# A change to a kernel

A Trainium2 kernel in Tile. Each change is traced through the code before it is run; then its result is given, and at the end why.

## The inputs

From the reference program:

~~~python
D_MODEL = 1024
BATCH = 1
SEQ = 256
DEPTH = 2
GRID_W = 64
MEM_LEN = 256
HEAD_DIM = 64
Q_BLOCK = 128
ROPE_THETA = 10000.0
LN_EPS = 1e-5
RMS_EPS = 1e-6
NA_HEADS = 4
NA_ROWS = 8
NA_COLS = 16
GQA_HEADS = 8
GQA_KV_HEADS = 2
GQA_GROUP = GQA_HEADS // GQA_KV_HEADS
MLA_HEADS = 4
MLA_Q_RANK = 256
MLA_KV_RANK = 128
MLA_NOPE = 64
MLA_ROPE = 32
MLA_V = 64
N_BRANCH = 3
A_WIDTH = NA_HEADS * HEAD_DIM
B_WIDTH = GQA_HEADS * HEAD_DIM
C_WIDTH = MLA_HEADS * MLA_V
IN_SPLITS = (A_WIDTH, A_WIDTH, A_WIDTH,
             B_WIDTH, GQA_KV_HEADS * HEAD_DIM, GQA_KV_HEADS * HEAD_DIM,
             MLA_Q_RANK, MLA_KV_RANK, MLA_ROPE,
             N_BRANCH * D_MODEL)
IN_COLS = sum(IN_SPLITS)
MEM_HEADS = 4
MEM_HEAD_DIM = D_MODEL // MEM_HEADS
D_FF = ((8 * D_MODEL // 3 + 127) // 128) * 128
N_EXPERTS = 8
TOP_K = 2
N_DENSE = (DEPTH + 1) // 2
N_MOE = DEPTH // 2
ALPHA = (2 * DEPTH) ** 0.25
BETA = (8 * DEPTH) ** -0.25
ATT_HEADS = D_MODEL // HEAD_DIM
MAX_REACH = 2048
def setup_inputs(seed=0):
    out = dict(first_inputs(seed))
    for name, value in second_inputs(seed + 1).items():
        if name != "x":
            out[name + "_2"] = value
    return out
def setup_inputs(seed=0):
    import zlib
    import numpy as np
    out = dict(_drawn_inputs(seed))
    spreads = {}
    factors = {'na_rpb': 2.83,
     'gqa_q_norm': 8.0,
     'gqa_k_norm': 8.0,
     'mla_q_norm': 4.377,
     'mla_kv_norm': 3.814,
     'ssm_a_re_2': 200.0,
     'ssm_glu_b_2': 8.0,
     'ssm_a_im_2': 30.76,
     'ssm_log_dt_2': 34.648,
     'ssm_b_re_2': 42.792,
     'ssm_b_im_2': 42.856,
     'ssm_c_re_2': 43.44,
     'ssm_c_im_2': 42.568}
    for name, (base, spread) in spreads.items():
        noise = np.random.default_rng([zlib.crc32(name.encode()), seed]).standard_normal(out[name].shape)
        drawn = base * np.exp(spread * noise) if base else spread * noise
        out[name] = jnp.asarray(drawn.astype(out[name].dtype))
    for name, factor in factors.items():
        out[name] = (out[name] * factor).astype(out[name].dtype)
    return out
~~~

## The kernel

This version passes the check below. Parts that the changes do not touch are left out, as marked.

~~~python
import math
from contextlib import ExitStack, contextmanager, nullcontext
import numpy as np
import concourse.bass as bass
import concourse.tile as tile
from concourse import mybir
from concourse.bass import ds, ts
F32 = mybir.dt.float32
F32R = mybir.dt.float32r
I32 = mybir.dt.int32
BF16 = mybir.dt.bfloat16
AF = mybir.ActivationFunctionType
# ... lines 13 to 15 left out
P = 128
T = 256
D = 1024
DEPTH = 2
ALPHA = (2 * DEPTH) ** 0.25
LN_EPS = 1e-5
RMS_EPS = 1e-6
D_FF = 2816
NE = 8
NEG = -1e30
RAW, WHL, LNF = 6, 4, 2
QB = "naqk"
# ... lines 28 to 35 stand in the diff
SPW = 4
EO = True
V0, V1, V2, V3 = (0, 512), (512, 512), (512, 256), (768, 256)
# ... lines 39 to 45 stand in the diff
XR, RR = 4, 2
ER, EX, EL, EY = 3, 1, 5, 24
EARLY = ([(0, i) for i in range(4, 9)] + [(ER, i) for i in range(5)] + [(EL, 0), (EL, 1)],
         [(EX, 16), (EX, 17), (0, EY)])
def AFF(nc):
    return nc.gpsimd
def ROTE(nc):
    return nc.vector
def NRM(nc):
    return nc.vector
HT = 128
# ... lines 57 to 64 left out
        self.at = [(x, k) for x in xs for k in range(x[0].shape[1])]
# ... lines 66 to 73 left out
class Net:
    def __init__(self, ctx, tc, I):
        self.tc, self.nc, self.I = tc, tc.nc, I
        nc = self.nc
        E = ctx.enter_context
        self.const = E(tc.tile_pool(name="const", bufs=1))
        self.rawpool, self.rawat = E(tc.tile_pool(name="raw", bufs=RAW)), dict(tag="raw")
        self.wh = E(tc.tile_pool(name="wh", bufs=WHL))
        self.wl = E(tc.tile_pool(name="wl", bufs=WHL))
        self.keep = E(tc.tile_pool(name="keep", bufs=1))
        self.act = None
        self.sm = E(tc.tile_pool(name="sm", bufs=2))
# ... lines 86 to 90 left out
        self.after = None
        self.step = None
        self.ring, self.ringat = None, -1
        self.cst = {}
        for n in ("ident", "pp"):
# ... lines 96 to 98 left out
        self.ident = self.cst["ident"]
        self.pp = self.cst["pp"]
    @contextmanager
    def phase(self, name):
        with self.tc.tile_pool(name=name, bufs=1, reuse_waits="tile") as p:
# ... lines 104 to 106 left out
    def mmps(self, name="ps", tag="ps"):
        return self.pm.tile([P, 512], F32, tag=tag, name=name, bufs={"ps": 3, "sc": 2, "pv": 1}[tag])
    def tps(self, name="tp"):
        return self.pt.tile([P, 512], F32, tag="tp", name=name)
    def bcast(self, row, n, tag, bufs=1):
        t = self.keep.tile([P, n], F32, tag=tag, name=tag, bufs=bufs)
        self.rowload(t, row)
        return t
    def rsqrt(self, out, var, n, eps, scale=1.0):
        v = self.nc.vector
        ve = self.sm.tile([P, n], F32, tag="rs_v", name="rs_v", bufs=3)
        t = self.sm.tile([P, n], F32, tag="rs_t", name="rs_t", bufs=3)
        v.tensor_scalar(ve, var, scale, eps, op0=ALU.mult, op1=ALU.add)
# ... lines 120 to 122 left out
        for _ in range(3):
# ... lines 124 to 130 left out
    def fetch(self, src, name="w"):
        k, n = src.shape
        raw = None
# ... lines 134 to 140 left out
        self.fetched = self.nc.sync.dma_start(raw, src.rearrange("(k p) c -> p k c", p=P))
        return raw
    def wtile(self, src, name="w"):
        nc = self.nc
        k, n = src.shape
        kb = k // P
        raw = self.ready.pop((src.tensor.name, src.offset), None)
        if raw is None:
            raw = self.fetch(src, name)
        self.turn += 1
        sub = nc.vector
        after = None
        if self.spare or self.share and self.turn % self.share == 0:
            sub, after = nc.gpsimd, self.after if self.spare else None
            self.spare = max(0, self.spare - 1)
        queue = self.tc.issue_after(after.ins) if after else nullcontext()
# ... lines 157 to 160 left out
        else:
            step = max(1, 1024 // n)
            parts = [(raw[:, a:min(kb, a + step)], a, min(kb, a + step)) for a in range(0, kb, step)]
        for r, a, b in parts:
            nc.scalar.copy(H[:, a:b], r)
            with queue:
                sub.tensor_tensor(L[:, a:b], r, H[:, a:b].bitcast(F32), op=ALU.subtract)
        return H, L
    def split(self, src, H, L, scale=None):
        nc = self.nc
        if scale is None:
            ins = nc.scalar.copy(H, src)
            nc.vector.tensor_tensor(L, src, H.bitcast(F32), op=ALU.subtract)
        else:
            ins = nc.scalar.activation(H, src, AF.Copy, scale=scale)
            nc.vector.scalar_tensor_tensor(L, src, scale, H.bitcast(F32), op0=ALU.mult, op1=ALU.subtract)
        return ins
    def mm3(self, ps, sH, sL, mH, mL, first, last, skip=False):
        mm = self.nc.tensor.matmul
        mm(ps, sH, mH, start=first, stop=False, skip_group_check=skip)
        mm(ps, sL, mH, start=False, stop=False, skip_group_check=skip)
        mm(ps, sH, mL, start=False, stop=last, skip_group_check=skip)
    def xT(self, kb, tag, bufs=1):
        pool = self.act
        if tag == "x":
            pool, bufs = self.keep, 2
# ... lines 187 to 189 left out
    def lin_tok(self, x, w, c0, n, evac, name="w", tag="ps", lag=False):
        xH, xL = x[0], x[1]
        kb = w.shape[0] // P
        steps = list(range(0, kb, 2))
        ps = [self.mmps(tag=tag) for _ in range(2)]
        tail = steps[-WHL:] if lag else []
        late = []
        def go(h, a, H, L):
            for k in range(a, min(kb, a + 2)):
                self.mm3(ps[h][:, :n], xH[:, k, ts(h, P)], xL[:, k, ts(h, P)], H[:, k - a], L[:, k - a],
                         k == 0, k == kb - 1)
        for a in steps:
            H, L = self.wtile(w[a * P:min(kb, a + 2) * P, c0:c0 + n], name)
            go(0, a, H, L)
            if a in tail:
                late.append((1, a, H, L))
            else:
                go(1, a, H, L)
        if lag:
            evac(0, ps[0][:, :n])
        for q in late:
            go(*q)
        for h in range(1 if lag else 0, 2):
            evac(h, ps[h][:, :n])
    def lin_tok_pair(self, x, w, evac):
        for c in range(2):
            self.lin_tok(x, w, 512 * c, 512, evac(c), name="wpo", tag=("ps", "sc")[c], lag=(c == 1))
    def lin_feat(self, x, w, c0, n, evac, name="w", tag="ps"):
        for c in range(0, n, 2 * P):
            ps = self.mmps(tag=tag)
            self.feat_mm(x, w, c0 + c, [ps[:, ts(i, T)] for i in range(2)], name, bank=True)
            for i in range(2):
                evac(c // P + i, ps[:, ts(i, T)])
    def feat_mm(self, x, w, c0, outs, name="w", bank=False):
        n = len(outs) - 1
        kb = w.shape[0] // P
        for a in range(0, kb, 4):
            b = min(kb, a + 4)
            H, L = self.wtile(w[a * P:b * P, c0:c0 + P * len(outs)], name)
# ... lines 229 to 232 left out
    def transpose_to(self, src, x, k0, half, nblk, gcol=None, bcol=None, scale=None):
        nc = self.nc
        xH, xL = x
        for a in range(0, nblk, 4):
            b = min(nblk, a + 4)
            tp = self.tps()
            for k in range(a, b):
                nc.tensor.transpose(tp[:, ts(k - a, P)], src[:, ts(k, P)], self.ident)
            dst = slice(k0 + a, k0 + b)
            hh, ll = xH[:, dst, ts(half, P)], xL[:, dst, ts(half, P)]
            src3 = tp[:, :(b - a) * P].rearrange("p (k t) -> p k t", t=P)
            if gcol is None:
                self.split(src3, hh, ll, scale)
# ... lines 246 to 248 left out
            else:
                for k in range(a, b):
                    g, o = gcol[:, k:k + 1], bcol[:, k:k + 1]
                    f = src3[:, k - a]
                    if a == 0:
                        nc.scalar.activation(f, f, AF.Identity, scale=g, bias=o)
# ... lines 255 to 260 left out
    def ln_stats(self, r, st=None):
        v = self.nc.vector
        mv = self.sm.tile([P, 2], F32, tag="ln_mv", name="ln_mv")
        rs = self.sm.tile([P, 1], F32, tag="ln_rs", name="ln_rs")
        nb = self.sm.tile([P, 1], F32, tag="ln_nb", name="ln_nb")
        if st is None:
            st = self.sm.tile([P, 2, 6], F32, tag="ln_st", name="ln_st")
# ... lines 268 to 272 left out
    def ln_scale(self, r, rs, nb):
        for c in range(2):
            self.nc.scalar.activation(r[:, ts(c, 512)], r[:, ts(c, 512)], AF.Identity, scale=rs, bias=nb)
    def layer_norm(self, r, idx, half, x):
        _, rs, nb = self.ln_stats(r)
# ... lines 278 to 285 left out
    def affine_now(self, rs, idx, hs):
        for c in range(2):
            sl = ts(c, 512)
            with self.tc.issue_after(self.fetched.ins):
                g = self.bcast(self.I["lng"][idx, sl], 512, "lngt")
                b = self.bcast(self.I["lnb"][idx, sl], 512, "lnbt")
# ... lines 292 to 294 left out
    def rowload(self, t, row):
        src = bass.AP(tensor=row.tensor, offset=row.offset, ap=[[0, P], [1, t.shape[-1]]])
        self.nc.sync.dma_start(t, src)
    def rtile(self):
        return self.keep.tile([P, D], F32, tag="rt", name="rt", bufs=2)
    def new_h(self):
        return [self.keep.tile([P, D], F32, tag=f"h{t}", name=f"h{t}", bufs=1) for t in range(2)]
    def embed(self):
# ... lines 303 to 305 left out
        rs = [self.rtile(), self.rtile()]
# ... lines 307 to 311 left out
    def residual_sum(self, x, w, mid=None):
        r = [self.rtile(), self.rtile()]
# ... lines 314 to 318 left out
        for c in range(2):
            self.lin_tok(x, w, c * 512, 512, evac(c), name="wres", lag=(c == 1))
# ... lines 321 to 331 left out
        ps = self.mmps("sc", "sc")
# ... lines 333 to 337 left out
    def att_probs(self, ps, scale, bias=None, pr=None):
        nc, v = self.nc, self.nc.vector
        if pr is None:
            pr = self.act.tile([P, 2, T], F32, tag="pr", name="pr", bufs=4)
        mx = self.sm.tile([P, 2], F32, tag="mx", name="mx", bufs=4)
        ng = self.sm.tile([P, 2], F32, tag="ng", name="ng", bufs=4)
        sm = self.sm.tile([P, 2], F32, tag="sm", name="sm", bufs=4)
        src = ps.rearrange("p (i k) -> p i k", k=T)
        if bias is not None:
            for i in range(2):
                v.tensor_tensor_reduce(pr[:, i], src[:, i], bias[:, i], scale, -3e38, op0=ALU.add, op1=ALU.max,
                                       accum_out=mx[:, i:i + 1])
            src, scale = pr, 1.0
        else:
            v.tensor_reduce(mx, src, axis=AX.X, op=ALU.max)
        v.tensor_scalar(ng, mx, -scale, None, op0=ALU.mult)
        for i in range(2):
            nc.scalar.activation(pr[:, i], src[:, i], AF.Exp, scale=scale, bias=ng[:, i:i + 1],
                                 accum_out=sm[:, i:i + 1])
        v.reciprocal(sm, sm)
        for i in range(2):
            NRM(nc).tensor_scalar(pr[:, i], pr[:, i], sm[:, i:i + 1], None, op0=ALU.mult)
        return pr
    def att_pT(self, pr, parts=None):
        nc = self.nc
        tp = self.tps()
        for t in range(2):
            for kb in range(2):
                nc.tensor.transpose(tp[:, kb * T + t * P:kb * T + t * P + P], pr[:, t, ts(kb, P)], self.ident)
        tp = tp.rearrange("p (k q) -> p k q", q=T)
        if parts:
            pT = [self.act.tile([P, 2, T], F32R, tag=n, name=n, bufs=4) for n in parts]
            self.split(tp, *pT)
        else:
            pT = self.act.tile([P, 2, T], F32, tag="pT", name="pT", bufs=4)
            nc.scalar.copy(pT, tp)
        return pT
    def att_pv(self, vs, pTs):
        ps = self.mmps("pv", "pv")
        for i in range(2):
            o = ps[64 * i:64 * i + 64, :T]
            for kb in range(2):
                self.nc.tensor.matmul(o, vs[i][kb], pTs[i][:, kb], start=kb == 0, stop=kb == 1, skip_group_check=True)
        return ps[:, :T]
    def rope(self, dst, src, cos, sin, half, tmp):
        v = self.nc.vector
        n = src.shape[1]
        c = cos.unsqueeze(1).to_broadcast([P, n, half])
        s = sin.unsqueeze(1).to_broadcast([P, n, half])
        a, b = src[:, :, :half], src[:, :, half:]
        t1, t2 = tmp[:, 0], tmp[:, 1]
        v.tensor_tensor(t1, a, s, op=ALU.mult)
        v.tensor_tensor(t2, b, s, op=ALU.mult)
        v.tensor_tensor(dst[:, :, :half], a, c, op=ALU.mult)
        v.tensor_tensor(dst[:, :, half:], b, c, op=ALU.mult)
        v.tensor_tensor(dst[:, :, :half], dst[:, :, :half], t2, op=ALU.subtract)
        v.tensor_tensor(dst[:, :, half:], dst[:, :, half:], t1, op=ALU.add)
# ... lines 395 to 399 left out
    def hybrid(self, x, l):
        nc, v, act = self.nc, self.nc.vector, self.act
        I = self.I
# ... lines 403 to 408 left out
        gn = self.sm.tile([P, 2, 64], F32, tag="gqan", name="gqan", bufs=1)
        for i, n in enumerate(("gqa_q_norm", "gqa_k_norm")):
            row = I[n][l]
            nc.sync.dma_start(gn[:, i], bass.AP(tensor=row.tensor, offset=row.offset, ap=[[0, P], [1, 64]]))
        z = [act.tile([P, 1440], F32, tag=f"z{t}", name=f"z{t}") for t in range(2)]
        def ev(c0, n):
            def f(t, ps):
                if n > 256:
                    nc.scalar.copy(z[t][:, c0:c0 + n // 2], ps[:, :n // 2])
                    nc.vector.tensor_copy(z[t][:, c0 + n // 2:c0 + n], ps[:, n // 2:])
                else:
                    nc.scalar.copy(z[t][:, c0:c0 + n], ps)
            return f
        self.lin_tok(x, w, 1536, 416, ev(1024, 416), name="wc")
        self.settle()
        cx = self.xT(3, "cx")
        for t in range(2):
            cz = z[t][:, 1024:1408]
            ss = self.sm.tile([P, 2], F32, tag="css", name="css")
            rr = self.sm.tile([P, 2], F32, tag="crr", name="crr")
            sq = act.tile([P, 256], F32, tag="scrA", name="csq")
            nc.scalar.activation(sq, cz[:, :256], AF.Square, scale=1.0 / 16, accum_out=ss[:, 0:1])
            nc.scalar.activation(sq[:, :128], cz[:, 256:], AF.Square, scale=128 ** -0.5, accum_out=ss[:, 1:2])
# ... lines 432 to 436 left out
        qkT = act.tile([P, 4, T], F32, tag="naqk", name="naqk")
        self.lin_feat(x, w, 0, 512, lambda b, ps: nc.scalar.mul(qkT[:, b], ps, 0.125 if b < 2 else 1.0), name="wna")
# ... lines 439 to 441 left out
        def ev_q(t, ps):
            nc.scalar.copy(qc[t], ps.rearrange("p (h d) -> p h d", d=96))
        def ev_kv(t, ps):
            p4 = ps.rearrange("p (h c d) -> p h c d", c=2, d=64)
            nc.scalar.copy(kc[t][:, :, :64], p4[:, :, 0])
            nc.vector.tensor_copy(vc[t], p4[:, :, 1])
        self.lin_tok((cx[0][:, :2], cx[1][:, :2]), I["mla_w_uq"][l], 0, 384, ev_q, name="wuq")
        self.lin_tok((cx[0][:, 2:], cx[1][:, 2:]), I["mla_w_ukv"][l], 0, 512, ev_kv, name="wukv")
        qcT = act.tile([96, 4, T], F32, tag="qcT", name="qcT")
        kcT = act.tile([96, 4, T], F32, tag="kcT", name="kcT")
        for t in range(2):
            tmp = act.tile([P, 2, 5, 16], F32, tag="scrC", name="ctmp")
# ... lines 454 to 457 left out
            for src, dst in ((qc[t], qcT), (kc[t], kcT)):
                tp = self.tps()
# ... lines 460 to 462 left out
        self.lin_tok(x, w, 512, 512, ev(0, 512), name="wb")
        self.lin_tok(x, w, 1024, 512, ev(512, 512), name="wb")
        yT = self.xT(8, "x")
        def attend(pairs, y0, scale, bias=None):
            def finish(b, hs, pTs):
                o = self.att_pv([vv for _, _, vv in hs], pTs)
                self.split(o, yT[0][:, y0 + b], yT[1][:, y0 + b])
            for b, hs in enumerate(pairs):
                pTs = []
                for i, (q, k, _) in enumerate(hs):
                    pr = None
                    if bias is not None:
                        pr = act.tile([P, 2, T], F32, tag="pr", name="nab", bufs=4)
                        nc.sync.dma_start(pr, bias[2 * b + i].rearrange("(t q) k -> q t k", q=P))
                    pTs.append(self.att_pT(self.att_probs(self.att_scores([q], [k]), scale, pr, pr)))
                finish(b, hs, pTs)
# ... lines 479 to 482 left out
        na = [[(qkT[64 * i:64 * i + 64, b], qkT[64 * i:64 * i + 64, 2 + b], hv(za, 2 * b + i)) for i in range(2)]
# ... lines 484 to 487 left out
        for t in range(2):
            qk = z[t][:, 256:896].rearrange("p (h d) -> p h d", d=64)
            sq = act.tile([P, 10, 64], F32, tag="scrA", name="gsq")
            ss = self.sm.tile([P, 10], F32, tag="gss", name="gss")
            rr = self.sm.tile([P, 10], F32, tag="grr", name="grr")
            nc.scalar.activation(sq, qk, AF.Square)
            v.tensor_reduce(ss, sq, axis=AX.X, op=ALU.add)
            self.rsqrt(rr, ss, 10, RMS_EPS, 1.0 / 64)
            v.tensor_tensor(sq, qk, rr.unsqueeze(2).to_broadcast([P, 10, 64]), op=ALU.mult)
            v.tensor_tensor(sq[:, :8], sq[:, :8], gn[:, 0:1].to_broadcast([P, 8, 64]), op=ALU.mult)
            v.tensor_tensor(sq[:, 8:], sq[:, 8:], gn[:, 1:2].to_broadcast([P, 2, 64]), op=ALU.mult)
            qr = qk
            tmp = act.tile([P, 2, 10, 32], F32, tag="scrC", name="gtmp")
            self.rope(qr, sq, cosb[:, t], sinb[:, t], 32, tmp)
            tp = self.tps()
            for b in range(4):
                nc.tensor.transpose(tp[:, ts(b, P)], qr[:, 2 * b:2 * b + 2, :].rearrange("p h d -> p (h d)"), self.ident)
            nc.scalar.copy(qb[:, :, ts(t, P)], tp.rearrange("p (b q) -> p b q", q=P))
            tp = self.tps()
            nc.tensor.transpose(tp[:, :P], qr[:, 8:10, :].rearrange("p h d -> p (h d)"), self.ident)
            nc.scalar.copy(kb[:, ts(t, P)], tp[:, :P])
# ... lines 509 to 516 left out
        def gates(br, c):
            for t in range(2):
                gt[br, c, t] = act.tile([P, 512], F32, tag=f"gt{t}", name=f"gt{t}", bufs=3)
            self.lin_tok(x, w, 1952 + 1024 * br + 512 * c, 512,
                         lambda t, ps: nc.scalar.activation(gt[br, c, t], ps, AF.Tanh, scale=0.5), name="wg")
        def project(br, nm, k0, kn, c):
# ... lines 523 to 529 left out
            self.lin_tok((yT[0][:, k0:k0 + kn], yT[1][:, k0:k0 + kn]), I[nm][l], 512 * c, 512, ev_p, name="wp")
        branches = (("w_proj_a", 0, 2), ("w_proj_b", 2, 4), ("w_proj_c", 6, 2))
        todo = [(br, c) for br in BRO for c in range(2)]
        def more(n):
            for _ in range(n):
# ... lines 535 to 537 left out
        mg.extend((self.rtile(), self.rtile()))
        for br in BRO:
# ... lines 540 to 542 left out
            for c in range(2):
                project(br, nm, k0, kn, c)
                if br == BRO[2]:
                    for t in range(2):
                        self.transpose_to(mg[t][:, ts(c, 512)], mx, 4 * c, t, 4, scale=0.5)
                more(1)
        return mx
    def mem_x(self, tag):
        x = self.xT(8, tag)
        self.mem = self.act
        m = self.act.tile([P, 2, D], F32, tag="mraw", name="mraw")
# ... lines 554 to 563 left out
    def memory_v(self, l, memx, c0, n):
        if c0 == 0:
            self.vm = [self.act.tile([P, 2, D], F32R, tag="vm" + q, name="vm" + q) for q in "hl"]
        vm = self.vm
        self.lin_tok(memx, self.I["mem_wkv"][l], D + c0, n,
                     lambda t, ps: self.split(ps, *(a[:, t, c0:c0 + n] for a in vm)), name="wmv")
# ... lines 570 to 577 left out
    def memory_attention(self, x, l, memx):
        nc, act = self.nc, self.act
        I = self.I
        self.fill(memx, l, FILL[l][0], SP[0])
        q = [self.mem.tile([P, 8, T], F32R, tag="mraw", name="qmh"), act.tile([P, 8, T], F32R, tag="qml", name="qml")]
        self.lin_feat(x, I["mem_wq"][l], 0, D, lambda b, ps: self.split(ps, q[0][:, b], q[1][:, b]), name="wmq")
        self.settle()
        yT = self.xT(8, "x")
        pTs = []
        for h in range(4):
# ... lines 588 to 593 left out
            pTs.append(self.att_pT(self.att_probs(ps, 1.0 / 16), ("pTh", "pTl")))
        self.fill(memx, l, FILL[l][1])
        for h in range(4):
            ps = self.mmps("pv", "pv")
            for j in range(2):
                for kb in range(2):
                    vs = [a[:, kb, h * 256 + j * P:h * 256 + j * P + P] for a in self.vm]
                    self.mm3(ps[:, ts(j, T)], *vs, pTs[h][0][:, kb], pTs[h][1][:, kb], kb == 0, kb == 1)
            self.split(ps.rearrange("p (j q) -> p j q", q=T), yT[0][:, 2 * h:2 * h + 2], yT[1][:, 2 * h:2 * h + 2])
        return yT
    def ffn(self, x, l):
# ... lines 605 to 607 left out
        for c in range(11):
# ... lines 609 to 611 left out
            for j, ps in enumerate(pss):
                s = self.sm.tile([P, T], F32, tag="sil", name="sil", bufs=2)
# ... lines 614 to 619 left out
    def moe_setup(self, idx):
# ... lines 621 to 631 left out
        for i, c in enumerate((C_LNG, C_LNB)):
            col = self.pp[:, c + 8 * idx:c + 8 * idx + 8].unsqueeze(2).to_broadcast([P, 8, NE])
            v.tensor_tensor(self.rgb[:, :, i], rr, col, op=ALU.mult)
        ps = self.mmps("rsum", "pv")
# ... lines 636 to 640 left out
    def prefetch(self, part):
        nc, act = self.nc, self.act
        if part == 0:
# ... lines 644 to 649 left out
            room += [[self.keep.tile([P, 512], F32, tag=n, name="early") for n in ("lngt", "lnbt")]]
            room += [[self.sm.tile([P, 512], F32, tag="lnf", name="early", bufs=LNF) for _ in range(2)]]
# ... lines 652 to 654 left out
        at = [(c + d, a) for c in range(0, 2560, 512) for d in (0, D_FF) for a in range(0, 8, 2)]
        for (e, i), t in zip(EARLY[part], room):
            c0, a = at[i]
            src = self.I["moe_w_gu"][0, e][a * P:(a + 2) * P, c0:c0 + 512]
            if isinstance(t, list):
                t = [u.unsqueeze(1) for u in t]
                for k in range(2):
                    nc.sync.dma_start(t[k][:, 0], src[k * P:k * P + P])
            else:
                t = t.rearrange("p (k c) -> p k c", k=2)
                nc.sync.dma_start(t, src.rearrange("(k p) c -> p k c", p=P))
            self.ready[src.tensor.name, src.offset] = t
    def logits(self, r, c):
# ... lines 668 to 672 left out
        for t in range(2):
# ... lines 674 to 676 left out
            tp = self.tps()
            for k in range(4):
                nc.tensor.transpose(tp[:, ts(k, P)], r[t][:, ts(a + k, P)], self.ident)
            nc.scalar.copy(f[:, a:a + 4], tp.rearrange("p (k q) -> p k q", q=P))
# ... lines 681 to 684 left out
    def route(self, r):
# ... lines 686 to 693 left out
        for t in range(2):
            rs, nb = self.stats[t]
            c = self.sm.tile([P, NE], F32, tag="rlc", name="rlc")
# ... lines 697 to 701 left out
        other, own = lg.unsqueeze(2).to_broadcast(s4), lg.unsqueeze(3).to_broadcast(s4)
# ... lines 703 to 705 left out
        v.tensor_tensor(c3, c3, self.cst["tri"].unsqueeze(1).to_broadcast([P, 2, 2 * NE * NE]), op=ALU.mult)
# ... lines 707 to 712 left out
        ps = self.mmps("pos", "pv")
        up, on = self.cst["upper16"], self.cst["ones16"]
# ... lines 715 to 725 left out
    def gates(self):
# ... lines 727 to 732 left out
        v.tensor_tensor(self.gate, lg, mx.unsqueeze(2).to_broadcast(sh), op=ALU.subtract)
# ... lines 734 to 737 left out
        v.tensor_tensor(self.gate, self.gate, mx.unsqueeze(2).to_broadcast(sh), op=ALU.mult)
# ... lines 739 to 746 left out
    def experts(self, acc, base, pairs):
# ... lines 748 to 753 left out
        for e0 in pairs:
# ... lines 755 to 759 left out
            for f in range(8):
                ps = self.tps("xg")
# ... lines 762 to 768 left out
                nc.scalar.activation(o, o, AF.Identity, scale=self.gcol[:, f:f + 1], bias=self.bcol[:, f:f + 1])
# ... lines 770 to 773 left out
    def expert(self, e, xg, pt, acc, first):
# ... lines 775 to 777 left out
        tp = self.tps("pT")
        ptf = pt.bitcast(F32)
        for t in range(2):
            nc.tensor.transpose(tp[:, ts(t, P)], ptf[:, t], self.ident)
        for t in range(2):
            mm(tp[:, 256:257], ptf[:, t], self.gate[:, t, e:e + 1], start=(t == 0), stop=(t == 1))
        ps_ = act.tile([P, 2, P], F32R, tag="pslot", name="pslot", bufs=2)
        nc.scalar.copy(ps_, tp[:, :256].rearrange("p (t s) -> p t s", s=P))
        gs = self.sm.tile([P, 1], F32, tag="gslot", name="gslot", bufs=2)
        v.tensor_copy(gs, tp[:, 256:257])
        hid = [act.tile([P, 22, P], F32R, tag=f"eh{q}", name=f"eh{q}") for q in "hl"]
        for c in range(6):
            n = min(512, D_FF - 512 * c)
            pa, pg = self.mmps("ea"), self.mmps("eg", "sc")
            for ps, c0 in ((pa, 512 * c), (pg, D_FF + 512 * c)):
                for a in range(0, 8, 2):
                    H, L = self.wtile(wgu[a * P:(a + 2) * P, c0:c0 + n], "we")
# ... lines 795 to 802 left out
            if self.step and e in SSMAT and c in SSMC:
                self.step(ins)
            tp = self.tps("eT")
            nb = n // P
            for k in range(nb):
                nc.tensor.transpose(tp[:, ts(k, P)], s[:, ts(k, P)], self.ident)
            self.split(tp[:, :n].rearrange("p (k t) -> p k t", t=P), hid[0][:, 4 * c:4 * c + nb],
                       hid[1][:, 4 * c:4 * c + nb])
        py = [self.mmps("ey"), self.mmps("ey", "sc")]
# ... lines 812 to 828 left out
    def moe(self, x, w, idx, between, after):
# ... lines 830 to 836 left out
        hs = [self.keep.tile([P, 2, D], F32R, tag="x" + q, name="hs" + q, bufs=2) for q in "hl"]
# ... lines 838 to 844 left out
        self.slots = self.pick(self.pos, 0)
# ... lines 846 to 855 left out
        more = [t[:, 4 * i:4 * i + 4].rearrange("p (k a) t -> p k (a t)", a=2)
                for t in (self.keep.tile([P, 8, T], F32, tag="x" + q, name="more", bufs=2) for q in "hl")
                for i in range(2)]
        own = [lambda: None] * RAW
        self.ring = own + [lambda t=t: t for t in more[:XR]]
        self.ring += [lambda: self.rtile().rearrange("p (k c) -> p k c", c=512)] * RR
        self.share = MSHARE
        self.spare, self.after = SPARE, last
        steps = between()
        self.step = lambda ins: self.behind(ins, steps)
        self.experts(acc, 0, range(0, NE, 2))
        for _ in steps:
            pass
        self.share, self.step, self.after, self.ring = 0, None, None, None
        self.accst = [act.tile([P, 2, 6], F32, name=f"accst{t}") for t in range(2)]
        for t in range(2):
            self.ln_sums(acc[t], self.accst[t])
        ahead = {}
        for w, c0, a in after[:RAW]:
            src = w[a * P:(a + 2) * P, c0:c0 + 512]
            ahead[src.tensor.name, src.offset] = self.fetch(src, "we")
        n = nc.values_load(self.cmax[0:1, 0:1], min_val=0, max_val=T)
        with self.tc.If(n > P):
            main = self.rawpool, self.rawat
            self.rawpool, self.rawat = self.keep, dict(tag="rt", bufs=2)
            self.experts(acc, P, range(0, NE, 2))
            for t in range(2):
                self.ln_sums(acc[t], self.accst[t])
            self.rawpool, self.rawat = main
        self.ready.update(ahead)
    def behind(self, ins, steps):
        with self.tc.issue_after(ins.ins):
            next(steps, None)
    def moe_norm(self, idx, l):
        nc, v, act = self.nc, self.nc.vector, self.act
        g, b = (act.tile([P, D], F32, tag=f"xg{q}", name=f"xg{q}", bufs=3) for q in "hl")
# ... lines 892 to 898 left out
        for t in range(2):
            _, rs, nb = self.ln_stats(self.h[t], self.accst[t])
# ... lines 901 to 906 left out
    def rms_scale(self, tmp, after):
        nc, v, act = self.nc, self.nc.vector, self.act
        one = act.tile([P, P], F32, tag=tmp[0], name="rone", bufs=tmp[1])
        nc.gpsimd.memset(one, 1.0)
        ss = self.sm.tile([P, 2], F32, tag="pn_s", name="pn_s")
        rs = act.tile([P, 2], F32, name="pn_r")
        for t in range(2):
            with self.tc.issue_after(after.ins):
                nc.scalar.activation(self.rtile(), self.h[t], AF.Square, accum_out=ss[:, t:t + 1])
        self.rsqrt(rs, ss, 2, RMS_EPS, 1.0 / D)
        ps = self.tps("row")
        for t in range(2):
            dg = act.tile([P, P], F32, tag=tmp[0], name="rdg", bufs=tmp[1])
            v.tensor_scalar(dg, self.ident, rs[:, t:t + 1], None, op0=ALU.mult)
            nc.tensor.matmul(ps[:, ts(t, P)], one, dg, start=True, stop=True)
        row = act.tile([P, T], F32, name="rrow")
        nc.scalar.copy(row, ps[:, :T])
        return rs, row
    def post_norm(self, x, w, l, out=None):
        nc, v = self.nc, self.nc.vector
        gg = [self.bcast(self.I["post_norm_2"][l, ts(c, 512)], 512, n) for c, n in enumerate(("lngt", "lnbt"))]
        y = [self.rtile(), self.rtile()]
        ss = [self.sm.tile([P, 2], F32, tag="po_s", name="po_s") for t in range(2)]
        def ev(c):
            def f(t, ps):
                j = self.sm.tile([P, 512], F32, tag="lnf", name="sqj", bufs=LNF)
# ... lines 933 to 937 left out
                rs = self.sm.tile([P, 1], F32, tag="po_r", name="po_r")
                self.rsqrt(rs, ss[t][:, 0:1], 1, RMS_EPS, 1.0 / D)
# ... lines 940 to 975 left out
    def ssm_prepare(self):
        nc, v, act = self.nc, self.nc.vector, self.act
        I = self.I
# ... lines 979 to 1028 left out
        re, im, ct, t1 = small("ss_re"), small("ss_im"), small("ss_ct"), small("ss_t1")
        v.scalar_tensor_tensor(im, sn, 2.0, cs, op0=ALU.mult, op1=ALU.mult)
        v.scalar_tensor_tensor(ct, sn, -2.0, sn, op0=ALU.mult, op1=ALU.mult)
        v.scalar_tensor_tensor(re, ct, 1.0, em, op0=ALU.add, op1=ALU.mult)
        tt(re, re, ct, ALU.add)
# ... lines 1034 to 1037 left out
        tt(t1, ai, ai, ALU.mult)
        tt(nr, nr, t1, ALU.add)
        v.reciprocal(nr, nr)
        tt(kr, re, ar, ALU.mult)
        tt(t1, im, ai, ALU.mult)
        tt(kr, kr, t1, ALU.add)
        tt(kr, kr, nr, ALU.mult)
        tt(ki, im, ar, ALU.mult)
        tt(t1, re, ai, ALU.mult)
        tt(ki, ki, t1, ALU.subtract)
        tt(ki, ki, nr, ALU.mult)
        self.cmat = rot.tile([P, 2, 16, 32], F32, tag="ssck", name="ssck")
        for p0 in range(0, 16, 8):
            yield
            q8 = slice(p0, p0 + 8)
            B = [P, 8, 32]
            krb, kib = (a[:, q8].unsqueeze(2).to_broadcast(B) for a in (kr, ki))
            cm = [act.tile(B, F32, tag=f"ssc{i}", name=f"ssc{i}") for i in range(2)]
            t5 = act.tile(B, F32, tag="ssct", name="ssct")
            for i in range(2):
                nc.sync.dma_start(cm[i], I["ssm_c"][:, i, q8])
            c0, c1 = self.cmat[:, 0, q8], self.cmat[:, 1, q8]
            tt(c0, cm[0], krb, ALU.mult)
            tt(t5, cm[1], kib, ALU.mult)
            tt(c0, c0, t5, ALU.subtract)
            tt(t5, cm[0], kib, ALU.mult)
            tt(c1, cm[1], krb, ALU.mult)
            v.scalar_tensor_tensor(c1, c1, -1.0, t5, op0=ALU.mult, op1=ALU.subtract)
        W = HT + 1
# ... lines 1067 to 1069 left out
        for q4 in range(0, 16, 2):
            yield
            B = [P, 2, W]
            it = iot.unsqueeze(1).to_broadcast(B)
            phb, plb = (a[:, q4:q4 + 2].unsqueeze(2).to_broadcast(B) for a in (ph, pl))
            f = act.tile(B, F32, tag="ssc0", name="ssf")
            g = act.tile(B, F32, tag="ssc1", name="ssg")
            rv = ROTE(nc)
            rt = lambda o, a, b, op: rv.tensor_tensor(o, a, b, op=op)
            rt(f, it, phb, ALU.mult)
            rv.tensor_scalar(g, f, m, -m, op0=ALU.add, op1=ALU.add)
            rt(f, f, g, ALU.subtract)
            rt(g, it, plb, ALU.mult)
            rt(f, f, g, ALU.add)
            for j, off in ((1, 0.0), (0, 0.25)):
# ... lines 1085 to 1087 left out
                rt(g, f, g, ALU.subtract)
                rv.tensor_scalar(g, g, 0.4999999, -0.4999999, op0=ALU.min, op1=ALU.max)
                nc.scalar.activation(self.rot[:, j, q4:q4 + 2], g, AF.Sin, scale=2 * math.pi)
        self.nsin = rot.tile([P, 16], F32, name="nsin")
        v.tensor_scalar(self.nsin, self.rot[:, 1, :, HT], -1.0, None, op0=ALU.mult)
    def ssm(self, u):
        nc, v, act = self.nc, self.nc.vector, self.act
        mm = nc.tensor.matmul
        NH = T // HT
        B = [P, 2 * NH, HT]
        zs = []
        for po in range(4):
            del zs[:]
            for pq in range(4):
# ... lines 1102 to 1107 left out
                c = self.rot[:, 0, p, :HT].unsqueeze(1).to_broadcast(B)
                s = self.rot[:, 1, p, :HT].unsqueeze(1).to_broadcast(B)
                m1 = act.tile([P, 2, T], F32, tag="sm1", name="sm1", bufs=5)
                q = [act.tile([P, 2, T], F32, tag="sm2", name="sm2", bufs=4) for _ in range(2)]
# ... lines 1112 to 1117 left out
                v.tensor_tensor(z[:, 1], z[:, 1], q[0][:, 0], op=ALU.subtract)
                r = self.decay[:, p:p + 1].to_broadcast([P, HT])
                init = [0.0, 0.0]
                for h in range(NH):
                    if h:
                        ini = self.sm.tile([P, 2], F32, tag="sini", name="sini")
# ... lines 1124 to 1135 left out
                v.tensor_tensor(m1[:, 0], z[:, 0], q[1][:, 1], op=ALU.subtract)
# ... lines 1137 to 1144 left out
                       start=(j == 0), stop=(j == 1), skip_group_check=True, tile_position=(0, 32 * pq))
            y = u[:, po]
            v.scalar_tensor_tensor(y, y, self.pp[:, C_D + po:C_D + po + 1], ps[:, :T], op0=ALU.mult, op1=ALU.add)
            t2 = self.sm.tile([P, T], F32, tag="sil", name="sg", bufs=2)
            nc.scalar.activation(t2, y, AF.Square)
            v.tensor_scalar(t2, t2, 0.044715, 1.0, op0=ALU.mult, op1=ALU.add)
            v.tensor_tensor(t2, t2, y, op=ALU.mult)
            nc.scalar.activation(t2, t2, AF.Tanh, scale=math.sqrt(2 / math.pi))
            v.scalar_tensor_tensor(y, t2, 1.0, y, op0=ALU.add, op1=ALU.mult)
# ... lines 1154 to 1162 stand in the diff
        nc.tensor.matmul(ps[:, :P], q[:, :P], k[:, :P], start=True, stop=True)
        nc.tensor.matmul(ps[:, P:3 * P], q[:, P:], k, start=True, stop=True)
        mx, ng, sm = (self.sm.tile([P, 2], F32, tag=n, name=n, bufs=4) for n in ("mx", "ng", "sm"))
        cols = [slice(0, P), slice(P, 3 * P)]
        parts = [pr[:, c] for c in cols]
        for i, c in enumerate(cols):
            v.tensor_tensor_reduce(pr[:, c], ps[:, c], bias[:, c], scale, -3e38, op0=ALU.add, op1=ALU.max,
                                   accum_out=mx[:, i:i + 1])
        v.tensor_scalar(ng, mx, -1.0, None, op0=ALU.mult)
        for i, a in enumerate(parts):
            nc.scalar.activation(a, a, AF.Exp, bias=ng[:, i:i + 1], accum_out=sm[:, i:i + 1])
        v.reciprocal(sm, sm)
        for i, a in enumerate(parts):
            nc.scalar.activation(a, a, AF.Copy, scale=sm[:, i:i + 1])
        return pr
    def causal_pT(self, pr):
        pT = self.epool.tile([P, 3 * P], F32, tag="pT", name="pT", bufs=4)
        tp = self.tps()
        for i in range(3):
            self.nc.tensor.transpose(tp[:, ts(i, P)], pr[:, ts(i, P)], self.ident)
        self.nc.scalar.copy(pT, tp[:, :3 * P])
        return pT
    def causal_pv(self, vs, pTs):
        ps = self.mmps("pv", "pv")
        mm = self.nc.tensor.matmul
        for i in range(2):
            o = ps[64 * i:64 * i + 64, :T]
            mm(o, vs[i][0], pTs[i][:, :T], start=True, stop=False, skip_group_check=True)
            mm(o[:, P:], vs[i][1], pTs[i][:, T:], start=False, stop=True, skip_group_check=True)
        return ps[:, :T]
    def even(self, x):
        nc, v, act = self.nc, self.nc.vector, self.act
        I = self.I
        w = I["even_w_in_2"][0]
        self.epool = act
        rs, row = self.rms_scale(("pT", 4), self.evacuated)
        re = self.load_tok("rope_e", pool=act)
        bias = act.tile([P, 3 * P], F32, name="dil_bias")
        nc.sync.dma_start(bias, I["dil_bias"])
        y = act.tile([P, 4, T], F32, tag="su", name="su")
        qkT = [act.tile([P, 8, T], F32, tag=n, name=n) for n in ("eqT", "ekT")]
        vv = act.tile([P, 2, D], F32, tag="ev", name="ev")
        gs = act.tile([P, 4, T], F32, tag="egs", name="egs")
        mx = self.xT(8, "x")
# ... lines 1207 to 1234 stand in the diff
                                for i in range(2)], pTs)
            m = self.sm.tile([P, T], F32, tag="sil", name="sil", bufs=2)
            (nc.gpsimd if PGA else v).tensor_tensor(m, o, ga[b], op=ALU.mult)
            self.split(m, mx[0][:, b], mx[1][:, b], 0.5)
        self.share, self.spare = ESHARE, 4
        with self.phase("ssm"):
            self.bmat = self.act.tile([P, 4, 2, P], F32, tag="ssb", name="ssb")
            nc.sync.dma_start(self.bmat, I["ssm_b"])
            pairs = self.ssm(y)
            def step(n):
                for _ in range(n):
# ... lines 1246 to 1269 stand in the diff
            smx = self.xT(4, "smx")
            gx = self.xT(4, "sgx")
            for b in range(0, 4, GXW):
                self.split(y[:, b:b + GXW], gx[0][:, b:b + GXW], gx[1][:, b:b + GXW], 0.5)
            hb = self.sm.tile([P, 4], F32, tag="ghb", name="ghb", bufs=1)
            v.tensor_scalar(hb, self.pp[:, C_GB:C_GB + 4], 0.5, None, op0=ALU.mult)
            def glu(b, ps):
                s = self.sm.tile([P, T], F32, tag="sil", name="sil", bufs=2)
                nc.scalar.activation(s, ps, AF.Tanh, scale=0.5, bias=hb[:, b:b + 1])
# ... lines 1279 to 1285 stand in the diff
            self.post_norm(Cat(mx, smx), I["even_w_out_2"][0], 0)
    def odd(self, x, out):
        nc, v, act = self.nc, self.nc.vector, self.act
        I = self.I
        w = I["odd_w_in_2"][0]
        inv = act.tile([P, 4, 16], F32, name="invc")
        nc.sync.dma_start(inv, I["inv_count"])
        self.spare, self.share = SP[3], OSHARE
        rs, row = self.rms_scale(("pn", 5), self.evacuated)
        mixed = self.xT(16, "hid")
        Z = 16
        g2 = nc.gpsimd
        def pool(b, ps):
# ... lines 1299 to 1302 left out
            v.tensor_tensor(u[:, Z:], ps, row, op=ALU.mult)
            cur, sh = u, 1
            while sh < win:
                nx = act.tile([P, Z + T], F32, tag="pn", name="pn", bufs=5)
                lo = Z - (win - 2 * sh)
                (g2 if sh in OPOOL else v).tensor_tensor(nx[:, lo:], cur[:, lo:], cur[:, lo - sh:Z + T - sh], op=ALU.add)
                cur, sh = nx, 2 * sh
            m = self.sm.tile([P, T], F32, tag="sil", name="pmx", bufs=2)
            v.scalar_tensor_tensor(m, cur[:, Z:], 1.0 / win, u[:, Z:], op0=ALU.mult, op1=ALU.subtract)
            v.tensor_tensor(m[:, :win], cur[:, Z:Z + win], inv[:, g, :win], op=ALU.mult)
            v.tensor_tensor(m[:, :win], m[:, :win], u[:, Z:Z + win], op=ALU.subtract)
# ... lines 1314 to 1316 left out
        self.lin_feat(x, w, 2048, 2048, lambda b, ps: self.silu2(gs[:, b], ps, row), name="wog")
        yx = self.xT(16, "oy")
        for g in range(4):
            def ev(b, ps, g=g):
                b = 4 * g + b
                s = self.sm.tile([P, T], F32, tag="sil", name="sil", bufs=2)
# ... lines 1323 to 1328 left out
    def run(self, out):
        I = self.I
        with self.phase("kv") as self.kvp:
# ... lines 1332 to 1335 left out
            for l in range(DEPTH):
                with self.phase(f"hyb{l}"):
                    x = self.hybrid(x, l)
                with self.phase(f"mem{l}"):
                    memx = self.mem_x("mem")
                    self.spare = SPW
                    x = self.residual(x, I["w_out"][l], 1 + 3 * l)
                    self.spare = 0
                    with self.phase("matt"):
                        x = self.memory_attention(x, l, memx)
                    if l == 0:
                        x = self.residual(x, I["mem_wo"][l], 2)
                        self.fill(memx, 1, FILL[2][0], SP[1])
                        with self.phase("ffn"):
                            x = self.ffn(x, l)
                        self.fill(memx, 1, FILL[2][1], SP[2])
        with self.phase("rot") as self.rotp:
            with self.phase("moe"):
                w = I["even_w_in_2"][0]
                self.moe(x, I["mem_wo"][1], 5, self.ssm_prepare, [(w, c, a) for c in (0, 512) for a in range(0, 8, 2)])
                x = self.moe_norm(6, 0)
            with self.phase("even"):
                self.even(x)
        with self.phase("odd"):
            self.odd(self.pre_norm(1), out)
def tile_kernel(tc, I, out):
    with ExitStack() as ctx:
        Net(ctx, tc, I).run(out)
def layout(inputs):
    f = np.float32
    a = {n: np.ascontiguousarray(v) for n, v in inputs.items()}
    I = {n: a[n] for n in (
        "w_in", "gqa_q_norm", "gqa_k_norm", "mla_w_uq", "mla_w_ukv", "w_proj_a", "w_proj_b", "w_proj_c", "w_out",
        "mem_wq", "mem_wkv", "mem_wo", "ffn_w_gu", "ffn_w_down", "moe_router", "moe_w_gu", "moe_w_down",
# ... lines 1370 to 1376 left out
    lng = np.concatenate([a["emb_ln_g"][None], a["ln_g"].reshape(6, D)])
    lnb = np.concatenate([a["emb_ln_b"][None], a["ln_b"].reshape(6, D)])
# ... lines 1379 to 1383 left out
    c0 = np.clip(c - 8, 0, 48)
    ok = (c[None, :] >= c0[:, None]) & (c[None, :] < c0[:, None] + 16)
# ... lines 1386 to 1413 left out
    mult = (dl <= 128).astype(int) + (dl % 4 == 0) + (dl % 16 == 0)
    mult = np.where(dl >= 0, mult, 0)
# ... lines 1416 to 1418 left out
    I["inv_count"] = np.broadcast_to(
        np.stack([1.0 / np.minimum(tt_ + 1, w) for w in (2, 4, 8, 16)]).astype(f), (P, 4, 16)).copy()
    I["ident"] = np.eye(P, dtype=f)
# ... lines 1422 to 1425 left out
    I["tri"] = np.broadcast_to(tri.reshape(-1), (P, 2 * NE * NE)).copy()
    I["iota128"] = np.broadcast_to(np.arange(P, dtype=f), (P, P)).copy()
    I["iota256"] = np.broadcast_to(np.arange(T, dtype=f), (P, T)).copy()
    return {n: np.ascontiguousarray(v) for n, v in I.items()}
def kernel(**inputs):
# ... lines 1431 to 1434 left out
    arrays, I = {}, {}
    for n, v in layout(inputs).items():
        arrays[f"in_{n}_dram"] = v
        I[n] = nc.dram_tensor(f"in_{n}_dram", v.shape, mybir.dt.from_np(v.dtype), kind="ExternalInput").ap()
    out = nc.dram_tensor("out_0_dram", (1, T, D), F32, kind="ExternalOutput").ap()
# ... lines 1440 to 1443 left out
~~~

## The check

Each version is built for the chip and then run in the instruction-level simulator with its race detector on. The run must end, and the outputs must be finite and agree with the reference within bounds. A version can fail by a data race, a semaphore race, a deadlock, NaN or inf, wrong values, a read of memory that it has not written, or a refusal by the build. The simulator fills memory that was never written with NaN and refuses most reads of bytes that still belong to an earlier tile. Tile gives a tile its slot at its first write; tiles of one tag take their slots in the order in which the code first writes them, while other ready work may be reordered; a deadlock over slots is found when the kernel is built.

## Change 1, to the kernel above

~~~diff
--- before.py
+++ after.py
@@ -28,8 +28,7 @@
 MSHARE, ESHARE, GSHARE = 0, 1, 2
 OSHARE = 0
 PGA = False
-PSIL = False
-ESTEP = (2, 2, 2, 1, 6)
+ESTEP = (2, (2, 2, 2, 2, 2, 1), 6)
 OPOOL = (1, 4)
 SPARE = 0
 BRO = (0, 1, 2)
@@ -39,7 +38,6 @@
 START = (0, 1, 2, 3)
 FILL = (((V0, V2), (V3,)), ((V0, V2), (V3,)), ((0, 1), (2, 3)))
 GXW = 1
-GSAT = (4, 5)
 SP = (4, 4, 4, 6)
 SSMAT = (1, 2, 3, 4, 5, 6, 7)
 SSMC = (1, 4)
@@ -1154,9 +1152,9 @@
             yield
     def silu2(self, dst, ps, row):
         s = self.sm.tile([P, T], F32, tag="sil", name="sil", bufs=2)
-        (self.nc.gpsimd if PSIL else self.nc.vector).tensor_tensor(dst, ps, row, op=ALU.mult)
-        self.nc.scalar.activation(s, dst, AF.Tanh, scale=0.5)
-        self.nc.vector.scalar_tensor_tensor(dst, s, 1.0, dst, op0=ALU.add, op1=ALU.mult)
+        self.nc.vector.tensor_tensor(ps, ps, row, op=ALU.mult)
+        self.nc.scalar.activation(s, ps, AF.Tanh, scale=0.5)
+        self.nc.vector.scalar_tensor_tensor(dst, s, 1.0, ps, op0=ALU.add, op1=ALU.mult)
     def causal_probs(self, pr, q, k, scale, bias):
         nc, v = self.nc, self.nc.vector
         ps = self.mmps("sc", "sc")
@@ -1207,28 +1205,34 @@
         ga = {}
         def scaled(dst):
             return lambda t, ps: nc.scalar.activation(dst(t), ps, AF.Copy, scale=rs[:, t:t + 1])
-        def qk(i, between):
-            z = [self.rtile(), self.rtile()]
-            for c in range(2):
-                self.lin_tok(x, w, D * i + 512 * c, 512, scaled(lambda t: z[t][:, ts(c, 512)]), name="weq")
-                between[c]()
+        def qk(i, c):
+            z = self.rtile().rearrange("p (t c) -> p t c", t=2)
+            self.lin_tok(x, w, D * i + 512 * c, 512, scaled(lambda t: z[:, t]), name="weq")
+            h4 = z.rearrange("p t (h d) -> p t h d", d=64)
+            B = [P, 2, 8, 8]
+            co, si = (re[:, :, 8 * j:8 * j + 8].unsqueeze(2).to_broadcast(B) for j in range(2))
+            t1, t2 = (act.tile(B, F32, tag="etmp", name="etmp", bufs=2) for _ in range(2))
+            lo, hi = h4[:, :, :, :8], h4[:, :, :, 8:16]
+            for o, p, q, op in ((t1, lo, si, ALU.mult), (t2, hi, si, ALU.mult), (lo, lo, co, ALU.mult),
+                                (hi, hi, co, ALU.mult), (lo, lo, t2, ALU.subtract), (hi, hi, t1, ALU.add)):
+                v.tensor_tensor(o, p, q, op=op)
             for t in range(2):
-                h3 = z[t].rearrange("p (h d) -> p h d", d=64)
-                tmp = act.tile([P, 2, 16, 8], F32, tag="etmp", name="etmp")
-                self.rope(h3[:, :, :16], h3[:, :, :16], re[:, t, :8], re[:, t, 8:], 8, tmp)
-                for a in range(0, 8, 4):
-                    tp = self.tps()
-                    for b in range(4):
-                        nc.tensor.transpose(tp[:, ts(b, P)], z[t][:, ts(a + b, P)], self.ident)
-                    nc.scalar.copy(qkT[i][:, a:a + 4, ts(t, P)], tp.rearrange("p (b q) -> p b q", q=P))
+                tp = self.tps()
+                for b in range(4):
+                    nc.tensor.transpose(tp[:, ts(b, P)], z[:, t, ts(b, P)], self.ident)
+                nc.scalar.copy(qkT[i][:, 4 * c:4 * c + 4, ts(t, P)], tp.rearrange("p (b q) -> p b q", q=P))
+        def values(c):
+            self.lin_tok(x, w, 2 * D + 512 * c, 512, scaled(lambda t: vv[:, t, ts(c, 512)]), name="wev")
         def gate(b, ps):
             ga[b] = act.tile([P, T], F32, tag="ega", name="ega", bufs=2)
             self.silu2(ga[b], ps, row)
         def attend(b):
-            pr = self.rtile()
-            pTs = [self.causal_pT(self.causal_probs(pr[:, 512 * i:512 * i + 3 * P],
-                                                    *(a[64 * i:64 * i + 64, b] for a in qkT), 0.125, bias))
-                   for i in range(2)]
+            if b % 2:
+                prs = [self.sm.tile([P, 512], F32, tag="lnf", name="epr", bufs=LNF) for i in range(2)]
+            else:
+                prs = [self.keep.tile([P, 512], F32, tag=n, name="epr") for n in ("lngt", "lnbt")]
+            pTs = [self.causal_pT(self.causal_probs(prs[i][:, :3 * P], *(a[64 * i:64 * i + 64, b] for a in qkT),
+                                                    0.125, bias)) for i in range(2)]
             if b % 2 == 0:
                 self.lin_feat(x, w, 3072 + P * b, 256, lambda i, ps: gate(b + i, ps), name="wega")
             o = self.causal_pv([[vv[:, t, 64 * (2 * b + i):64 * (2 * b + i) + 64] for t in range(2)]
@@ -1246,24 +1250,19 @@
                     next(pairs, None)
             def state():
                 self.lin_feat(x, w, 4096, 512, lambda b, ps: v.tensor_tensor(y[:, b], ps, row, op=ALU.mult), name="weu")
-            qk(0, [state, lambda: step(ESTEP[0])])
-            qk(1, [lambda: step(ESTEP[0])] * 2)
-            for c in range(2):
-                self.lin_tok(x, w, 2 * D + 512 * c, 512, scaled(lambda t: vv[:, t, ts(c, 512)]), name="wev")
-                step(ESTEP[1])
             def gate_s(i):
                 self.lin_feat(x, w, 4608 + 256 * i, 256, lambda b, ps: self.silu2(gs[:, 2 * i + b], ps, row),
                               name="wegs")
-            for i in range(2):
-                if GSAT[i] < 0:
-                    gate_s(i)
-            step(ESTEP[2])
-            for b in range(ESTEP[4]):
+            state()
+            for job in (lambda: qk(0, 0), lambda: qk(1, 0), lambda: values(0)):
+                job()
+                step(ESTEP[0])
+            late = [lambda: qk(0, 1), lambda: qk(1, 1), lambda: values(1), lambda: gate_s(0), lambda: gate_s(1)]
+            for b in range(ESTEP[2]):
                 attend(b)
-                for i in range(2):
-                    if GSAT[i] == b:
-                        gate_s(i)
-                step(ESTEP[3])
+                for job in late[b:b + 1]:
+                    job()
+                step(ESTEP[1][b])
             step(16)
         self.share = GSHARE
         with self.phase("glu"):
@@ -1279,7 +1278,7 @@
                 v.scalar_tensor_tensor(s, s, 1.0, y[:, b], op0=ALU.add, op1=ALU.mult)
                 v.tensor_tensor(s, s, gs[:, b], op=ALU.mult)
                 self.split(s, smx[0][:, b], smx[1][:, b], 0.125)
-            for b in range(ESTEP[4], 8):
+            for b in range(ESTEP[2], 8):
                 attend(b)
             self.lin_feat(gx, I["ssm_glu_w_2"][0], 0, 512, glu, name="wglu")
             self.share = 0
~~~

### Trace

**Step 1. The hunks in order.**
- Constants: `PSIL` and `GSAT` go; `ESTEP` becomes `(2, (2, 2, 2, 2, 2, 1), 6)`.
- `silu2`: the product with `row` is written back into the PSUM tile `ps`; `dst` is written only by the last instruction.
- `qk(i, c)`: one `rt` tile viewed [P, 2, 512], two `etmp` tiles of [P, 2, 8, 8], rope on both halves at once, four blocks of `qkT[i]` per call.
- `values(c)`: the old `wev` loop body as a function.
- `attend`: `pr` moves from `rt` to `lngt`/`lnbt` (even b) or `lnf` (odd b).
- The schedule: `state()` comes first, then `qk(0, 0)`, `qk(1, 0)`, `values(0)`; the other jobs follow attends 0 to 4. This touches the order on tags `raw`, `wh`, `wl`, the PSUM tags and `self.ready`.
- The glu phase: `ESTEP[4]` becomes `ESTEP[2]`, still 6.

**Step 2. Constants.** Are all indices legal? `ESTEP[0]` = 2, `ESTEP[1][b]` is read for b = 0..5 of a six-entry tuple, and `ESTEP[2]` = 6. Steps requested: 3·2 = 6 before the attends, then 2+2+2+2+2+1 = 11, then `step(16)`, which may run past the generator's end because of `next(pairs, None)`. No index is out of range.

**Step 3. `silu2`.** Does any operand break a PSUM rule? `tensor_tensor(ps, ps, row)` has one PSUM input, an SBUF input and a 4-byte PSUM output on VectorE. The PSUM page of the Trainium skill allows at most one PSUM tensor input and 4-byte writes. The last instruction reads `s` in SBUF and `ps` in PSUM, also one. Both halves of a `lin_feat` tile share a bank, but both matmul groups precede `evac`, and Tile orders accesses of two engines to one bank. Values: (tanh(u/2)+1)·u, as before. This place is sound.

**Step 4. `qk` arithmetic and shapes.** For c = 0, `lin_tok` evacuates [P, 512] into `z[:, t]`, t = 0, 1. `h4` is [P, 2, 8, 64]; `re[:, :, 8*j:8*j+8]` is [P, 2, 8], unsqueezed and broadcast to [P, 2, 8, 8]. The six operations give t1 = lo·sin, t2 = hi·sin, lo = lo·cos − t2, hi = hi·cos + t1, the same as `rope`. Three free dimensions are used; `s4` and `unsqueeze(3)` in `route` have the same rank, though its consuming lines are left out. Two `etmp` tiles of 512 bytes replace one of 1024. The transposes put block 4c+b of half t in `qkT[i][:, 4c+b, ts(t, P)]`. The result agrees with the old layout.

**Step 5. Are the reads of `attend` written in time?** Attends 0 to 3 read `qkT` blocks 0..3 and `vv` columns up to 64·7+64 = 512, which `qk(0, 0)`, `qk(1, 0)` and `values(0)` write. After attend 0 comes `qk(0, 1)`, after 1 `qk(1, 1)`, after 2 `values(1)`. Attend 3 needs nothing more, and attend 4 finds blocks 4..7 and columns 512..1023 written. `gate_s(0)` and `gate_s(1)` run after attends 3 and 4, before `glu` reads `gs`. Every source precedes its reader.

**Step 6. The new homes of `pr`.** Even b takes one tile each of `lngt` and `lnbt`, odd b two of `lnf` with bufs=LNF=2. `causal_probs` writes columns 0:128 and 128:384, and `causal_pT` reads exactly those three blocks. The tiles are dead after the transposes, within the same `attend`. `post_norm` takes its `lngt`, `lnbt` and `lnf` tiles after attend 7. No tile is held across a later request of its own tag.

**Step 7. The new order on the weight slots.** The suspicion: does `state()` find a free `raw` slot? At the end of `moe`:

`for w, c0, a in after[:RAW]:` with `ahead[src.tensor.name, src.offset] = self.fetch(src, "we")`.

`RAW` = 6 and the pool is `tile_pool(name="raw", bufs=RAW)`. `run` still passes `for c in (0, 512) for a in range(0, 8, 2)`, so the six tiles are (0,0), (0,2), (0,4), (0,6), (512,0), (512,2). `self.ring` was set to None just before, so the ring offers no substitute. These six writes fill all six slots. The `If` block draws its weights from `keep` tag `rt`, then restores `self.rawpool, self.rawat = main`, and `self.ready.update(ahead)` hands the six over.

The printed `even` lines request no weights before the jobs. Old first trips: `qk(0)` began with column 0 and popped four ready tiles, freeing four slots; then `state` fetched with two slots held; then column 512 popped the other two.

New first trip: `state()` calls `lin_feat(x, w, 4096, 512, ...)`, so `feat_mm` asks `wtile(w[0:512, 4096:4352])`. That key is not in `self.ready`, so `fetch` needs a new `raw` tile, the seventh. Lines 134 to 140, which allocate it, are left out; `rawpool` and `rawat` are the stores the printed code swaps for it.

**Step 8. Can a slot come free without `state`?** A ready tile is released after its copy and its subtract:

`nc.scalar.copy(H[:, a:b], r)` and `sub.tensor_tensor(L[:, a:b], r, H[:, a:b].bitcast(F32), op=ALU.subtract)`.

For tile (0,0) those stand in `qk(0, 0)`, after all of `state()`. The scheduler may advance ready work, so the copy alone could move up. But it is the first write of an `H` tile, from `wh` with `WHL` = 4 slots. The allocating lines 157 to 160 are left out; `tail = steps[-WHL:]` shows the four slots counted as common to the weight tiles.

Tiles of one tag get their slots in code order. `state` has 2 column chunks and kb = 8 in steps of 4, so 4 `wtile` calls whose `H` tiles come first. The first of them can be written only after its DMA into `raw`, and that DMA needs a slot.

The cycle: DMA of `state`'s first weight → release of ready tile (0,0) → its copy into an `H` of `qk(0, 0)` → the earlier first write of `state`'s `H` → that same DMA. Nothing breaks it.

**Step 9. The later trip, apart from that.** Tiles (512,0) and (512,2) now wait until `qk(0, 1)`, after attend 0. They would hold two of six slots through `qk(1, 0)`, `values(0)` and the first `wega`, leaving four. That slows prefetching but makes no cycle.

**Step 10. Weighing.** The arithmetic, operands and attention buffers hold up. The fault is the place of `state()`: it requests a seventh `raw` tile while the six prefetched ones await consumers behind it. It does not depend on a lucky schedule, since the order of first writes in `wh` is fixed, and it would appear while the kernel is built. The remaining doubt is the omitted allocation lines. The forecast is a deadlock over slots.

Verdict before the run: it deadlocks (chance of passing: 9 in 100).

### Result

The version deadlocked.

~~~text
DeadlockException: Deadlock detected!
Tile weu_r_24867 (needed by I-24868, InstDMACopy from kernel.py::139) is waiting for a slot of tag 'raw' of pool 'raw' (bufs=6); all of that tag's slots are held by we_r_16754, we_r_16756, we_r_16758, we_r_16760, we_r_16762, we_r_16764.
If the tiles on a line above must be live at the same time, raise bufs= for their tag or give some of them another tag.
  line 1439, in kernel: with tile.TileContext(nc, schedule_with_timeline_sim=True) as tc:
~~~

## Trying a fix

Steps 7 and 8 found it: weu_r_24867 is the seventh tile that state() requests in pool raw (bufs=6), and the six we_r tiles, 16754 to 16764, are the prefetched ones. A repair must consume the four column-0 tiles before state(), whose y must still precede the first step.

~~~diff
--- before.py
+++ after.py
@@ -1254,6 +1254,8 @@
                 self.lin_feat(x, w, 4608 + 256 * i, 256, lambda b, ps: self.silu2(gs[:, 2 * i + b], ps, row),
                               name="wegs")
+            qk(0, 0)
             state()
-            for job in (lambda: qk(0, 0), lambda: qk(1, 0), lambda: values(0)):
+            step(ESTEP[0])
+            for job in (lambda: qk(1, 0), lambda: values(0)):
                 job()
                 step(ESTEP[0])
~~~

qk(0, 0) pops four ready tiles without a new fetch, so state() has four free raw slots and only two stay held. Those two wait for qk(0, 1) after attend 0, whose predecessors rotate through four slots, so no cycle remains. The step count stays at three times 2, and y is written before the first. Faults hidden by the deadlock, in the four-dimensional rope or the attention buffers, remain possible but look unlikely. Chance of passing: 87 in 100.

The patched version passed the check.

The run confirms that consuming the column-0 tiles before `state()` lifts the refusal; the patched version was not run on a chip. The patch cures the fault for the check and gives up only the first place of `state()`.

"A repair must consume" is too strong: a shorter list passed by `run` to `moe` would leave `raw` slots free for `state()`, though no run tries that. "The seventh tile that state() requests" is its first request, the seventh tile needed in the pool.

## Why change 1 failed

The rule is Tile's: a new tile of a full tag waits for the release of a holder, and tiles of one tag are first written in code order. A holder whose consumer is coded behind the waiting request may therefore be unable to leave.

Before the change, `between[c]()` ran `state` only after the column-0 `lin_tok` of `qk(0, ...)`. That call popped four prefetched tiles and freed their slots.

On a chip. The build stops while the instructions are being ordered, so no program exists and nothing reaches a chip.

The trace in hindsight. The forecast was right, for the right cause. Step 7 decided it, and its count of the tiles is borne out by the message. Step 8 closes the cycle through `wh`; that link rests partly on left-out allocation lines, and the message neither shows nor contradicts it. The result settles the doubt of step 7 about lines 134 to 140: the fetch does take a tile of tag `raw`.

The claim of step 9 that the two held tiles make no cycle held as well: in the patched version the two tiles of column 512 still wait for `qk(0, 1)`, and no deadlock follows. The patched version keeps the new `qk`, `silu2` and `attend`, which supports the closings of steps 2 to 6 in the simulator only.

To carry over. When a change reorders the consumers of prefetched tiles, list the prefetched keys against the requests of the new order. At each request that is not among the keys, count the slots that are still held; if all are, check whether any holder can be released without that request.
